# A change to a kernel

A Trainium2 kernel in raw Bass for eight cores. Each change is traced through the code before it is run; then its result is given, and at the end why.

## The inputs

From the reference program:

~~~python
D_MODEL = 1024
BATCH = 8
SEQ = 2048
DEPTH = 2
DEC_BATCH = 128
DEC_SEQ = 8
PAST_LEN = 16384
PAGE_SIZE = 128
MIX_WIDTH = D_MODEL
POOL_WIDTH = MIX_WIDTH // 2
CONV_WIDTH = MIX_WIDTH - POOL_WIDTH
POOL_WINDOWS = (2, 4, 8, 16)
N_POOL_GROUPS = len(POOL_WINDOWS)
POOL_GC = POOL_WIDTH // N_POOL_GROUPS
POOL_BUF = max(POOL_WINDOWS) - 1
CONV_K = 3
CONV_BUF = CONV_K - 1
N_CONV_HEADS = 8
D_FF = 4 * D_MODEL
PLE_DIM = 256
IN_COLS = POOL_WIDTH + 3 * CONV_WIDTH
EPS = 1e-6
kernel_name = "hybrid_pool_shortconv_decoder_step"
def setup_inputs(seed: int = 0) -> dict:
    key = jax.random.key(seed)
    ks = jax.random.split(key, 24)
    n = lambda k, s, sc=1.0: jax.random.normal(k, s, jnp.float32) * sc
    return {
        "x_prompt": n(ks[0], (BATCH, SEQ, D_MODEL)),
        "x_sample": n(ks[1], (DEC_BATCH, DEC_SEQ, D_MODEL)),
        "state_pool": n(ks[2], (DEPTH, DEC_BATCH, POOL_BUF, POOL_WIDTH)),
        "state_conv": n(ks[3], (DEPTH, DEC_BATCH, CONV_BUF, CONV_WIDTH)),
        "p_prompt": n(ks[4], (DEPTH, BATCH, SEQ, PLE_DIM)),
        "p_sample": n(ks[5], (DEPTH, DEC_BATCH, DEC_SEQ, PLE_DIM)),
        "norm_mix": 1.0 + n(ks[6], (DEPTH, D_MODEL), 0.05),
        "w_in": n(ks[7], (DEPTH, D_MODEL, IN_COLS), D_MODEL ** -0.5),
        "pool_w": n(ks[8], (DEPTH, N_POOL_GROUPS, POOL_GC, POOL_GC), POOL_GC ** -0.5),
        "pool_scale": 1.0 + n(ks[9], (DEPTH, POOL_WIDTH), 0.1),
        "conv_w": n(ks[10], (DEPTH, CONV_K, CONV_WIDTH), CONV_K ** -0.5),
        "conv_b": n(ks[11], (DEPTH, CONV_WIDTH), 0.02),
        "w_out": n(ks[12], (DEPTH, MIX_WIDTH, D_MODEL), MIX_WIDTH ** -0.5),
        "norm_mlp": 1.0 + n(ks[13], (DEPTH, D_MODEL), 0.05),
        "w_up": n(ks[14], (DEPTH, D_MODEL, D_FF), D_MODEL ** -0.5),
        "w_down": n(ks[15], (DEPTH, D_FF, D_MODEL), D_FF ** -0.5),
        "norm_ple": 1.0 + n(ks[16], (DEPTH, D_MODEL), 0.05),
        "w_ple_gate": n(ks[17], (DEPTH, D_MODEL, D_MODEL), D_MODEL ** -0.5),
        "w_ple_proj": n(ks[18], (DEPTH, PLE_DIM, D_MODEL), PLE_DIM ** -0.5),
        "norm_f": 1.0 + n(ks[19], (D_MODEL,), 0.05),
    }
~~~

## The kernel

This version passes the check below. Parts that the changes do not touch are left out, as marked.

~~~python
import numpy as np
from contextlib import ExitStack
import concourse.bass as bass
import concourse.mybir as mybir
from concourse.bass_utils import run_bass_kernel_spmd
F32 = mybir.dt.float32
BF16 = mybir.dt.bfloat16
AF = mybir.ActivationFunctionType
ALU = mybir.AluOpType
NCORES = 8
D = 1024
KT = 8
# ... lines 13 to 16 left out
DEPTH = 2
# ... lines 18 to 25 left out
TW = [512, 512, 512, 512, 128]
TOFF = [0, 512, 1024, 1536, 2048]
NTOK = SEQ + NS
NT = 5
SMP = 4
NSLOT = 9
V_NMIX, V_NMLP, V_NPLE, V_NF, V_PSC, V_CW, V_CB = 0, 16, 32, 48, 56, 64, 88
NVEC = 96
# ... lines 34 to 45 left out
CHAIN = {1: "a", 6: "a", 7: "a", 4: "a", 5: "b", 3: "b", 2: "e"}
IN_CHAIN_BEFORE = {6: 1, 7: 6, 4: 7, 3: 5}
ADDED_TO = {1: (0, 0), 2: (0, 0), 6: (0, 1), 3: (0, 1), 4: (1, 0), 5: (1, 1), 7: (1, 1)}
COMPLETES = {2: (0, 0), 3: (0, 1), 4: (1, 0), 7: (1, 1)}
# ... lines 50 to 55 stand in the diff
    kind, l, q, p, two = group
    products = [(kind, l, q, p, mp, i) for i in PRODUCTS for mp in two]
    sample = [({"uprod": "up", "prod": "down"}[kind], l, q, c, SMP) for c in range(2 * two[0], 2 * two[0] + 4)] if p == 0 else []
    return sample + products if group == mlp_groups(l)[0] else products + sample
def mlp_keys(l):
    return [key for group in mlp_groups(l) for key in group_keys(group)]
def group_of(key):
    kind, l, q, p, mp, i = key
    return kind, l, q, p, TWOS[mp // 2]
def neighbour(group, by):
    groups = mlp_groups(group[1])
    n = groups.index(group) + by
    return groups[n] if 0 <= n < len(groups) else None
# ... lines 69 to 74 stand in the diff
def gate_order(l):
    alone = lambda t: [(c, t) for c in range(KT)]
    woven = []
    for c in range(4):
# ... lines 79 to 91 left out
def shared(nm):
    return nm[0] == "fin" and nm[2] in (2, 3)
def applied_on_pool(nm, k):
    return shared(nm) and k in ((1, 3, 5) if nm[2] == 2 else (1, 4, 6))
def weight_blocks():
    out = []
    for l in range(DEPTH):
        for half in range(2):
            out += [("in", l, part * 2 + half) for part in (0, 2, 3, 1)]
# ... lines 101 to 108 left out
BLOCKS = weight_blocks()
BLOCK_NO = {b: i for i, b in enumerate(BLOCKS)}
def block_of(key):
    kind, l = key[0], key[1]
# ... lines 113 to 115 left out
    if kind in ("up", "down"):
        return (kind, l, key[2] * 4 + key[3] // 2)
    if kind in ("uprod", "prod"):
# ... lines 119 to 128 left out
class Plan:
# ... lines 130 to 135 left out
        self.at = None
        self.slot, self.loads, self.slot_user, self.free = {}, {}, [None] * NSLOT, [True] * NSLOT
# ... lines 138 to 141 left out
    def take_bank(self, key, hold=False):
        if self.oldest:
            self.next_bank = min((b for b in range(8) if b not in self.held and b not in self.open), key=lambda b: self.closed[b])
        while self.next_bank in self.held:
# ... lines 146 to 151 left out
        if key[0] in ("in", "out", "up", "down", "gate", "ple"):
            self.slot_user[self.slot[block_of(key)]] = key
        return b
    def more(self, limit=None):
        if limit is not None:
            self.limit = limit
        while self.issued < min(self.limit, len(BLOCKS)) and any(self.free):
            blk = BLOCKS[self.issued]
            s = self.free.index(True)
            if blk[0] == "sum" and blk[2] == 0:
                pairs = [i for i in range(NSLOT - 1) if self.free[i] and self.free[i + 1]]
                if not pairs:
                    break
                s = pairs[0]
            elif blk[0] == "sum":
                s = self.slot["sum", blk[1], 0] + 1
                assert self.free[s]
            self.slot[blk], self.free[s] = s, False
            self.before_load[blk] = self.slot_user[s]
            if blk[0] != "sum":
                self.loads.setdefault(self.at, []).append(blk)
            self.issued += 1
    def done_with(self, *blks):
        for blk in blks:
# ... lines 176 to 183 left out
        to = self.now + by
# ... lines 185 to 198 left out
    def unit(self, key, t, n=KT):
        self.at = key
        self.advance(n * (TW[t] / 2400.0 + 0.0025))
    def follow(self, nm, k, wait, lag, pace, gap=1.5, then=None, head=None, slow=0.0, late=0.3, behind=None):
        t = nm[2]
        gathered = gathers(nm)
        def square():
# ... lines 206 to 262 left out
        self.after(wait, square)
# ... lines 264 to 271 left out
        self.at = "end"
# ... lines 273 to 294 left out
        self.at = ("first", "lead", 1)
# ... lines 296 to 300 left out
        self.at = ("first", "end", 1)
# ... lines 302 to 310 left out
        self.at = ("in", 0, "b", 1, 3)
# ... lines 312 to 315 left out
        for half in in_halves(l):
# ... lines 317 to 335 left out
    def out_stage(self, l):
# ... lines 337 to 339 left out
        for c, t in by_tile():
            key = ("out", l, c, t)
            self.take_bank(key)
            if t not in (2, 3):
                self.follow(("mlp", l, t), c, 0.0, 5.0, 1.0, behind=sums if t == 1 else None)
            if (c, t) == (2, 2):
                for j in range(1, 5):
                    self.put("sums", mlp_groups(l)[0], j)
# ... lines 348 to 350 left out
    def mlp_stage(self, l):
# ... lines 352 to 354 left out
        for k in range(KT):
            self.follow(("mlp", l, 2), k, 2.0 + 3.2 * k, 5.0, 3.2, gap=20.0, slow=3.0)
            self.follow(("mlp", l, 3), k, 57.6 + 3.2 * k, 5.0, 3.2, gap=20.0, slow=3.0)
        tokens = {("prod", l, 3, 0, 3, 3): (1,), ("uprod", l, 0, 1, 0, 1): (2,), ("uprod", l, 0, 1, 1, 1): (3,), ("uprod", l, 0, 1, 0, 5): (4,)}
        self.limit = BLOCK_NO["gate", l, 0]
        for key in keys:
            small = key[0] in ("up", "down")
            if small:
                self.take_bank(key)
                if key[:3] == ("down", l, 3):
                    self.follow(("ple", l, SMP), key[3], 2.0, 8.0, 5.0, gap=6.0, late=5.0)
            else:
                kind, _, q, p, mp, i = key
                chain = ({"uprod": "uchain", "prod": "chain"}[kind], l, q, p, mp, CHAIN[i])
# ... lines 369 to 375 stand in the diff
                follower = neighbour(group_of(key), 1)
                if mp % 2 and i in WEIGHT_SUM_OF and follower and follower[3] == 0:
                    self.put("sums", follower, WEIGHT_SUM_OF[i])
# ... lines 379 to 384 stand in the diff
            if not small and i in (4, 3, 2):
                self.open.discard(self.bank[chain])
                self.closed[self.bank[chain]] = self.now
            if last[block_of(key)] == key:
                self.done_with(block_of(key))
# ... lines 390 to 396 stand in the diff
            self.follow(("ple", l, 2), k, 0.5 + 1.4 * k, 5.0, 2.0)
            self.follow(("ple", l, 3), k, 16.0 + 2.2 * k, 5.0, 1.5)
    def gate_stage(self, l):
        last = l == DEPTH - 1
        for c, t in gate_order(l):
            joined = ("fin" if last else "mix", l if last else l + 1, 1) if t == SMP else None
            nm = ("fin", l, t) if last else ("mix", l + 1, t)
            self.take_bank(("gate", l, c, t))
            self.take_bank(("ple", l, c, t))
            if last:
                later = t == 3 and on_pool(c, t)
                pace = {SMP: 0.5, 1: 1.1, 2: 1.3, 3: 0.6}.get(t, 2.0)
                self.follow(nm, c, 4.4 if later else 3.0, 3.5 if t == 3 else 4.5, pace, gap=1.0 if t == 3 else 1.5, then="store", head=joined)
            else:
                pace = 0.9 if t == SMP else 2.4 if t == 3 else 2.0
                self.follow(nm, c, 3.0, 4.5, pace, gap=10.0 if t == 3 else 1.5, head=joined,
                            slow=3.0 if t == 3 else 0.0)
            self.unit(("gate", l, c, t), t, 10)
            if c % 2 and t == 3:
                self.done_with(("gate", l, c // 2))
                if c == KT - 1:
                    self.done_with(("ple", l, 0))
PLAN = Plan()
def norm_column(nm):
    return {"mix": V_NMIX + nm[1] * 8, "mlp": V_NMLP + nm[1] * 8, "ple": V_NPLE + nm[1] * 8, "fin": V_NF}[nm[0]]
class Signal:
    def __init__(self, nc, es, name, known, by=1):
        self.sem, self.name, self.by, self.n = es.enter_context(nc.semaphore(name)), name, by, 0
        self.known, self.seen = None if known is None else known[name], {}
    def up(self, key=None):
        self.n += self.by
        self.seen[key] = self.n
        return self.by
    def at(self, key):
        return 1 if self.known is None else self.known[key]
def program(known):
    nc = bass.Bass("TRN2", target_bir_lowering=False)
    dt_in = lambda name, shape: nc.dram_tensor(name, shape, F32, kind="ExternalInput").ap()
    dt_out = lambda name, shape: nc.dram_tensor(name, shape, F32, kind="ExternalOutput").ap()
    x_p = dt_in("x_p", [4, 128, KT, 512])
    x_s = dt_in("x_s", [128, KT, NS])
    sp_in = dt_in("sp_in", [DEPTH, 128, 4, NSEQ * POOL_BUF])
    sc_in = dt_in("sc_in", [128, DEPTH, 4, NSEQ * CONV_BUF])
    p_in = dt_in("p_in", [DEPTH, 128, 2, NTOK])
    vecs = dt_in("vecs", [128, NVEC])
# ... lines 442 to 449 stand in the diff
    y_s = dt_out("y_s", [128, KT, NS])
    npp = dt_out("npp", [DEPTH, 128, 4, POOL_BUF])
    ncp = dt_out("ncp", [DEPTH, 128, 4, CONV_BUF])
    nps = dt_out("nps", [DEPTH, 128, 4, NSEQ * POOL_BUF])
    ncs = dt_out("ncs", [DEPTH, 128, 4, NSEQ * CONV_BUF])
    kept_sums = nc.dram_tensor("kept_sums", [DEPTH, 16, 4, 128, 1024], BF16).ap()
    plan = PLAN
    bank, steps, loads = plan.bank, plan.steps, plan.loads
    es = ExitStack()
    with es:
        sb = lambda name, shape, dt: es.enter_context(nc.sbuf_tensor(name, shape, dt))
        h = [sb(f"h{t}", [128, KT, TW[t]], F32) for t in range(NT)]
        xn = [sb(f"xn{t}", [128, KT, TW[t]], BF16) for t in range(NT)]
        fm_all = sb("fm", [128, KT * NTOK], BF16)
        fm = [fm_all[:, KT * TOFF[t]:KT * (TOFF[t] + TW[t])].rearrange("p (k n) -> p k n", k=KT) for t in range(NT)]
        ring = sb("ring", [128, NSLOT, KT * 256], BF16)
# ... lines 466 to 485 left out
        T_T = [af(0, 528), af(528, 528)]
# ... lines 487 to 490 left out
        TOKENS = {"uprod": {1: in_pE[:, 0:2048], 2: in_pE[:, 2048:4096], 4: in_arena[:, 0:2048]},
                  "prod": {1: spare[:, 0:2048], 2: spare[:, 2048:4096], 4: spare[:, 4096:6144]}}
# ... lines 493 to 501 left out
        def signal(name, by=1):
            made.append(Signal(nc, es, name, known, by))
            return made[-1]
        full = signal("full")
        sq, root, cE, cCV, zf, part, relu, fsq, sig, fold, scaled = [signal(n) for n in ("sq", "root", "cE", "cCV", "zf", "part", "relu", "fsq", "sig", "fold", "scaled")]
        sqv, xnd, cvp, win, tap, hres, tsum, whole, fsv, wsv, prod, pws, summed = [signal(n) for n in ("sqv", "xnd", "cvp", "win", "tap", "hres", "tsum", "whole", "fsv", "wsv", "prod", "pws", "summed")]
        const, add, eh_in, eh_out, kE, kS, kCV, cvh, hpool, rooted, wsum = [signal(n) for n in ("const", "add", "eh_in", "eh_out", "kE", "kS", "kCV", "cvh", "hpool", "rooted", "wsum")]
        slot_in = [signal(f"slot{i}", 16) for i in range(NSLOT)]
        late_in = [signal(f"late{i}", 16) for i in range(4)]
        x_in = [[signal(f"x{t}_{i}", 16) for i in range(n)] for t, n in enumerate((4, 4, 2, 2, 1))]
        sum_out = [signal(f"sum_out{j}", 16) for j in range(1, 5)]
        sum_in = [signal(f"sum_in{j}", 16) for j in range(1, 5)]
        vec_in, cvh_in, eh_load, pw_in, p_load = [signal(n, 16) for n in ("vec_in", "cvh_in", "eh_load", "pw_in", "p_load")]
        st_npp, st_ncp, st_nps, st_ncs = [signal(n, 16) for n in ("st_npp", "st_ncp", "st_nps", "st_ncs")]
        st_y = [signal(f"st_y{i}", 16) for i in range(4)]
        vcol = lambda c: vec[:, c:c + 1]
# ... lines 518 to 537 stand in the diff
                return
            for mp in mps:
                e.wait_ge(full.sem, full.at(was[:4] + (was[4][mp % 2], {1: 5, 2: 6, 3: 7, 4: 3}[j])))
            if was[3] == 0:
                e.wait_ge(sum_out[j - 1].sem, sum_out[j - 1].at(was))
        def weight_sums(e, group, j):
            kind, l, q, p, two = group
            for mp in two:
# ... lines 546 to 552 stand in the diff
                ahead = neighbour(group, -1)
                if ahead and j in (1, 2):
                    done, at = weight_sum_ready(2 * j, ahead, ahead[4][mp % 2])
                    e.wait_ge(done.sem, done.at(at))
# ... lines 557 to 559 left out
                if (kind, two, j, mp) == ("prod", TWOS[1], 1, 2):
                    e.wait_ge(tsum.sem, tsum.at((kind, l, q, p, 4, 1)))
                done, at = weight_sum_ready(j, group, mp)
                e.tensor_tensor(out=square(j), in0=a, in1=b, op=op).then_inc(done.sem, done.up(at))
        def kept(group, j):
            kind, l, q, p, two = group
            return kept_sums[l, q * 4 + (kind == "prod") * 2 + two[0] // 2, j - 1]
        def tokens_of(kind, p):
            return [xn[t] for t in PAIRS[p]] if kind == "uprod" else [fm[0], fm[1]]
        def token_sum(j, kind, p, k, n=1):
# ... lines 570 to 647 left out
        def tensor_program(e):
# ... lines 649 to 653 left out
            def weights_in(key, cc):
                blk = block_of(key)
                s = slot_in[plan.slot[blk]]
                e.wait_ge(s.sem, s.at(blk))
                if cc and BLOCK_NO[blk] < 4:
                    e.wait_ge(late_in[BLOCK_NO[blk]].sem, late_in[BLOCK_NO[blk]].at(blk))
            def product(key, cc, act, t, ready=None, n=KT):
                b, tw, blk = bank[key], TW[t], block_of(key)
# ... lines 662 to 666 left out
                mm.then_inc(full.sem, full.up(key))
# ... lines 668 to 671 left out
            def warm(i, n):
# ... lines 673 to 676 left out
                mm.then_inc(full.sem, full.up(key))
            def sum_squares(nm, q, first, last, k=None):
                b, tw = bank[("stat", nm)], TW[nm[2]]
                mm = e.matmul(ps[b][:, 0:tw], lhsT=ones[:], rhs=q[:, 0:tw], start=first, stop=last)
                mm.then_inc(full.sem, full.up(("stat", nm, k)))
            def behind(key):
                for step in steps.get(key, ()):
# ... lines 684 to 703 left out
                    elif step[0] == "fold":
                        _, l, i, gp = step
                        blk = ("out", l, i)
                        s = slot_in[plan.slot[blk]]
                        bank_free(step)
                        if gp == 0:
                            e.wait_ge(s.sem, s.at(blk))
# ... lines 711 to 715 left out
                        mm.then_inc(full.sem, full.up(step))
# ... lines 717 to 736 left out
            def lead(t, order):
                for i, k in order:
# ... lines 739 to 746 left out
                    if k == KT - 1:
                        mm.then_inc(full.sem, full.up(key))
            def share(key):
                kind, l, q, p, mp, i = key
                chain = ({"uprod": "uchain", "prod": "chain"}[kind], l, q, p, mp, CHAIN[i])
                group, blk, b = group_of(key), block_of(key), bank[chain]
# ... lines 753 to 756 left out
                else:
                    before = key[:5] + (IN_CHAIN_BEFORE[i],)
                    if kind == "prod":
# ... lines 760 to 766 left out
                if i in WEIGHT_SUM_OF:
                    s, at = weight_sum_ready(WEIGHT_SUM_OF[i], group, mp)
                    e.wait_ge(s.sem, s.at(at))
                if mp == 0 and (kind == "prod" or q == 0):
                    if i in TOKEN_SUM_OF:
                        e.wait_ge(tsum.sem, tsum.at((kind, l, q, p, TOKEN_SUM_OF[i], 1)))
                    elif kind == "uprod":
                        e.wait_ge(xnd.sem, xnd.at((("mlp", l, PAIRS[p][1 if i == 3 else 0]), KT - 1)))
                    else:
                        for c in {1: (2, 3), 2: (6, 7), 3: (6, 7)}[i]:
                            s, at = squared(l, q, c, PAIRS[p][1 if i == 3 else 0])
# ... lines 778 to 784 stand in the diff
                        act = token_sum(TOKEN_SUM_OF[i], kind, p, k)
                    else:
                        act = {1: lo[:, k, :], 2: lo[:, 4 + k, :], 3: hi[:, 4 + k, :]}[i]
                    mm = e.matmul(ps[b][:], lhsT=w, rhs=act, start=first and k == 0, stop=k == 3, skip_group_check=True)
                mm.then_inc(full.sem, full.up(key))
# ... lines 790 to 815 left out
            for l in range(DEPTH):
# ... lines 817 to 845 left out
                            e.wait_ge(fsq.sem, fsq.at(("up", l, q, KT - 1, t)))
                        product(key, c % 2, xn if key[0] == "up" else fm, t, normed(("mlp", l, t)) if key[:4] == ("up", l, 0, 0) else None)
                    behind(key)
                for c, t in gate_order(l):
# ... lines 850 to 860 left out
                    mm.then_inc(full.sem, full.up(key2))
                    behind(key)
            behind("end")
        def scalar_program(e):
            def take_root(nms):
                for nm in nms:
                    b, tw = bank[("stat", nm)], TW[nm[2]]
                    e.wait_ge(full.sem, full.at(("stat", nm, KT - 1 if nm[:2] == ("mix", 0) else None)))
# ... lines 869 to 878 left out
            def behind(key):
                for step in steps.get(key, ()):
                    if step[0] == "sq":
# ... lines 882 to 888 left out
                        if not gathers(nm):
                            if k == 0 and nm[0] == "fin":
                                e.wait_ge(full.sem, full.at(("gate", DEPTH - 1, KT - 1, 0)))
                            e.activation(out=xn[0 if nm[0] == "fin" else t][:, k, :], in_=h[t][:, k, :], func=AF.Square).then_inc(sq.sem, sq.up((nm, k)))
# ... lines 893 to 904 left out
                    elif step[0] == "fold":
                        _, l, i, gp = step
                        e.wait_ge(full.sem, full.at(step))
                        e.activation(out=ring[:, plan.slot[("out", l, i)], gp * 512:gp * 512 + 512], in_=ps[bank[step]][:], func=AF.Copy).then_inc(fold.sem, fold.up(step))
            def first_squares(nm, ks):
# ... lines 910 to 914 left out
                for k in ks:
                    e.wait_ge(x_part(t, k).sem, 16)
                    n = 8 * t + k
                    if n >= 10:
                        m = n - 10
                        e.wait_ge(full.sem, full.at(("stat", ("mix", 0, m // 8), m % 8)))
                    e.activation(out=first_sq[n % 10], in_=h[t][:, k, :], func=AF.Square).then_inc(sq.sem, sq.up((nm, k)))
            def copy_u(x):
                l, g, t = x
                b, tw = bank[("in", l, "u", g, t)], TW[t]
                e.wait_ge(full.sem, full.at(("in", l, "u", g, t)))
                was = u_before(x)
                if was:
                    e.wait_ge(win.sem, win.at(was))
                    if was[2] == SMP:
                        e.wait_ge(eh_out.sem, eh_out.at(was))
                    else:
                        e.wait_ge(kE.sem, kE.at(was))
# ... lines 933 to 936 left out
            def copy_c(x):
                l, g, t = x
                b, tw = bank[("in", l, "c", g, t)], TW[t]
                e.wait_ge(full.sem, full.at(("in", l, "c", g, t)))
                was = c_before(x)
                if was:
                    e.wait_ge(tap.sem, tap.at(("y",) + was))
                    e.wait_ge(kCV.sem, kCV.at(was))
                    e.wait_ge(zf.sem, zf.at(was))
                if x == (1, 0, 0):
                    e.wait_ge(prod.sem, prod.at((0, 7, 3)))
# ... lines 948 to 952 left out
            def first_tap(x):
# ... lines 954 to 957 left out
                was = c_last(x)
                if was:
                    e.wait_ge(tap.sem, tap.at(("y",) + was))
# ... lines 961 to 1002 left out
            for l in range(DEPTH):
# ... lines 1004 to 1017 left out
                def copy_part(key):
# ... lines 1019 to 1022 left out
                    if group:
                        _, _, wq, wp, two = group
# ... lines 1025 to 1034 left out
                    e.wait_ge(full.sem, full.at(key))
                    e.activation(out=PART[mp % 2][i], in_=ps[bank[("uchain", l, q, p, mp, CHAIN[i])]][:], func=AF.Copy).then_inc(part.sem, part.up(key))
                def relu_squared(q, p, two, i):
                    dm, dt = COMPLETES[i]
                    t = PAIRS[p][dt]
                    for mp in two:
                        key = ("uprod", l, q, p, mp, i)
                        if i == 4:
                            e.wait_ge(full.sem, full.at(key))
# ... lines 1044 to 1048 left out
                    for mp in two:
# ... lines 1050 to 1052 left out
                        e.activation(out=tokens_of("prod", p)[dt][:, 2 * mp + dm, :], in_=x, func=AF.Square).then_inc(fsq.sem, fsq.up(("up", l, q, 2 * mp + dm, t)))
                for key in mlp_keys(l):
# ... lines 1055 to 1062 left out
                    elif key[0] == "up":
                        _, _, q, c, t = key
                        x = ps[bank[key]][:, 0:TW[t]]
                        e.wait_ge(full.sem, full.at(key))
# ... lines 1067 to 1070 left out
                for c, t in gate_order(l):
                    key = ("gate", l, c, t)
                    b, tw, i = bank[key], TW[t], g_turns[key]
                    e.wait_ge(full.sem, full.at(key))
                    if i >= 2:
                        e.wait_ge(prod.sem, prod.at(g_keys[i - 2][1:]))
# ... lines 1077 to 1081 left out
            behind("end")
        def vector_program(e):
            def apply(nm, k):
                name, l, t = nm
# ... lines 1086 to 1091 stand in the diff
                        e.wait_ge(s.sem, s.at(stored_before[t]))
                    dst = yt[t % 2][:, k, 0:tw]
                else:
                    dst = xn[t][:, k, :]
                e.scalar_tensor_tensor(out=dst, in0=h[t][:, k, :], scalar=vcol(norm_column(nm) + k), in1=ps[b][:, 0:tw],
                                       op0=ALU.mult, op1=ALU.mult).then_inc(xnd.sem, xnd.up((nm, k)))
            def behind(key):
                for step in steps.get(key, ()):
# ... lines 1100 to 1105 left out
                    elif step[0] == "sum":
                        nm = step[1]
                        e.wait_ge(sq.sem, sq.at((nm, KT - 2)))
                        e.tensor_reduce(out=ssum7, in_=sqs[:, 0:KT - 1, :].rearrange("p k n -> p n k"), axis=mybir.AxisListType.X, op=ALU.add).then_inc(summed.sem, summed.up())
# ... lines 1110 to 1112 left out
            def token_sums(kind, l, q, p, j, half):
                lo, hi = tokens_of(kind, p)
                k = 2 * half
                block = lambda x, lower: x[:, 4 * lower + k:4 * lower + k + 2, :].rearrange("p k n -> p (k n)")
                T = lambda j: token_sum(j, kind, p, k, 2)
# ... lines 1118 to 1130 left out
                if j in (2, 4):
                    e.wait_ge(tsum.sem, tsum.at((kind, l, q, p, j // 2, half)))
                a = block(lo, 1) if j == 4 else block(hi, 0 if j == 1 else 1)
                b = {1: block(lo, 0), 3: block(hi, 0)}[j] if j % 2 else T(j // 2)
                e.tensor_tensor(out=T(j), in0=a, in1=b, op=ALU.subtract).then_inc(tsum.sem, tsum.up((kind, l, q, p, j, half)))
            def product_cv(x):
# ... lines 1137 to 1139 left out
                e.wait_ge(full.sem, full.at(("in", l, "v", g, t)))
# ... lines 1141 to 1146 left out
            def windows(x):
                l, g, t = x
                tw, w = TW[t], 2 << g
                E = E_of(x)
# ... lines 1151 to 1164 left out
                src = E
                if t == SMP or g == 1:
# ... lines 1167 to 1169 left out
                    for i in range(g + 1):
                        sh, v = 1 << i, (2 << i) - 1
                        T = T_T[i % 2]
                        e.wait_ge(win.sem, win.n)
                        e.tensor_tensor(out=T[:, v:n], in0=src[:, v:n], in1=src[:, v - sh:n - sh], op=ALU.add).then_inc(win.sem, win.up())
                        src = T
                else:
                    src = T_T[g % 2]
# ... lines 1178 to 1183 left out
                e.scalar_tensor_tensor(out=out, in0=tok(src), scalar=1.0 / w, in1=tok(E), op0=ALU.mult, op1=ALU.subtract).then_inc(win.sem, win.up(x if t else None))
                if t == 0:
# ... lines 1186 to 1188 left out
                    e.tensor_tensor(out=src[:, HE:HE + w - 1], in0=src[:, HE:HE + w - 1], in1=invcnt[:, 0:w - 1], op=ALU.mult).then_inc(win.sem, win.up())
                    e.wait_ge(win.sem, win.n)
                    e.tensor_tensor(out=out[:, 0:w - 1], in0=src[:, HE:HE + w - 1], in1=E[:, HE:HE + w - 1], op=ALU.subtract).then_inc(win.sem, win.up(x))
            def rest_of_conv(x):
# ... lines 1193 to 1202 left out
                e.wait_ge(full.sem, full.at(("in", l, "b", g, t)))
# ... lines 1204 to 1216 left out
            def first_square(t, k):
                n = 8 * t + k
                e.wait_ge(x_part(t, k).sem, 16)
                if n >= 10:
                    m = n - 10
                    e.wait_ge(full.sem, full.at(("stat", ("mix", 0, m // 8), m % 8)))
# ... lines 1223 to 1255 left out
            for l in range(DEPTH):
# ... lines 1257 to 1268 left out
                def residual(key, c, t):
                    e.wait_ge(full.sem, full.at(key))
# ... lines 1271 to 1274 left out
                def whole_part(key):
# ... lines 1276 to 1278 left out
                    e.wait_ge(full.sem, full.at(key))
                    e.tensor_tensor(out=x, in0=x, in1=ps[bank[("uchain", l, q, p, mp, CHAIN[i])]][:], op=ALU.add).then_inc(whole.sem, whole.up(key))
                def relu_squared(q, p, mp):
                    t = PAIRS[p][0]
                    x = PART[mp % 2][1]
                    e.wait_ge(whole.sem, whole.at(("uprod", l, q, p, mp, 2)))
                    e.scalar_tensor_tensor(out=fm[0][:, 2 * mp, :], in0=x, scalar=0.0, in1=x, op0=ALU.max, op1=ALU.mult).then_inc(fsv.sem, fsv.up(("up", l, q, 2 * mp, t)))
                def add_product(key):
# ... lines 1287 to 1291 left out
                    e.wait_ge(full.sem, full.at(key))
# ... lines 1293 to 1326 left out
                for c, t in gate_order(l):
                    key = ("gate", l, c, t)
                    tw, b2 = TW[t], bank[("ple", l, c, t)]
                    G = G_T[g_turns[key] % 2][:, 0:tw]
                    e.wait_ge(sig.sem, sig.at(key))
                    e.wait_ge(full.sem, full.at(("ple", l, c, t)))
                    if on_pool(c, t):
# ... lines 1334 to 1336 left out
                        e.tensor_tensor(out=TMP_T[i % 2][:, 0:tw], in0=G, in1=ps[b2][:, 0:tw], op=ALU.mult).then_inc(prod.sem, prod.up((l, c, t)))
                    else:
                        e.tensor_tensor(out=ps[b2][:, 0:tw], in0=G, in1=ps[b2][:, 0:tw], op=ALU.mult).then_inc(prod.sem, prod.up((l, c, t)))
                        e.wait_ge(prod.sem, prod.n)
# ... lines 1341 to 1343 left out
        def gpsimd_program(e):
            def load(blk):
                kind, l, i = blk
                s = plan.slot[blk]
                user = plan.before_load[blk]
                if user:
                    e.wait_ge(full.sem, full.at(user))
                if kind == "in":
                    dst, src = ring[:, s, :].rearrange("p (c n) -> p c n", c=2), w_in[l, i].rearrange("c p n -> p c n")
# ... lines 1353 to 1358 stand in the diff
                    if step[0] == "add" and step[2]:
                        nm, k = step[1], step[2]
                        n = gathered.index(nm)
                        acc = sqf[:, square_place(nm, 0), :]
# ... lines 1363 to 1366 left out
                        if k == KT - 1:
                            out = sqa[:, n % 2, :]
                            if n >= 2:
                                e.wait_ge(full.sem, full.at(("stat", gathered[n - 2], None)))
# ... lines 1371 to 1381 left out
                for blk in loads.get(key, ()):
                    load(blk)
            def head_u(x):
                l, g, t = x
                was = u_before(x)
                if was:
                    e.wait_ge(win.sem, win.at(was))
                if l == 1 and u_at[x] - u_at[(1, 0, 0)] < 4:
                    e.wait_ge(full.sem, full.at(("ple", 0, 7, 3)))
# ... lines 1391 to 1409 left out
            def head_cv(x):
                l, g, t = x
                was = c_before(x)
                if was:
                    e.wait_ge(tap.sem, tap.at(("y",) + was))
                if x == (1, 0, 0):
                    e.wait_ge(prod.sem, prod.at((0, 7, 3)))
# ... lines 1417 to 1453 left out
            for cc in range(2):
                for i in range(4):
                    o = slice(cc * KT * 128, (cc + 1) * KT * 128)
                    _, l, n = BLOCKS[i]
                    s = late_in[i] if cc else slot_in[i]
                    e.dma_start(out=ring[:, i, o], in_=w_in[l, n, cc]).then_inc(s.sem, s.up(BLOCKS[i]))
# ... lines 1460 to 1467 left out
            for l in range(DEPTH):
                for half in in_halves(l):
                    for grp in in_groups(l):
                        for g in (2 * half, 2 * half + 1):
# ... lines 1472 to 1479 left out
                                    keep_sum((l, g, t))
                                behind(("in", l, "v", g, t))
                                behind(("in", l, "b", g, t))
                for c, t in by_tile():
# ... lines 1484 to 1490 stand in the diff
                    key = ("gate", l, c, t)
                    if on_pool(c, t):
                        e.wait_ge(prod.sem, prod.at((l, c, t)))
# ... lines 1494 to 1496 left out
        def sync_program(e):
            def load_x(t):
                src = x_s if t == SMP else x_p[t]
                n = KT // len(x_in[t])
                for i, s in enumerate(x_in[t]):
                    e.dma_start(out=h[t][:, i * n:i * n + n, :], in_=src[:, i * n:i * n + n, :]).then_inc(s.sem, s.up(0))
            def store_y(t):
                i, nm = t % 2, ("fin", DEPTH - 1, t)
                n = 2 if shared(nm) else 4
                dst = y_s if t == SMP else y_p[t]
                for lo in range(0, KT, n):
# ... lines 1508 to 1513 left out
                    e.dma_start(out=dst[:, lo:lo + n, :], in_=yt[i][:, lo:lo + n, 0:TW[t]]).then_inc(s.sem, s.up(t))
# ... lines 1515 to 1519 left out
            e.dma_start(out=vec[:], in_=vecs).then_inc(vec_in.sem, vec_in.up(0))
# ... lines 1521 to 1528 left out
            for l in range(DEPTH):
# ... lines 1530 to 1533 left out
                e.dma_start(out=ncp[l], in_=carryCV[:]).then_inc(st_ncp.sem, st_ncp.up(l))
                e.wait_ge(eh_out.sem, eh_out.at((l, 3, SMP)))
                e.dma_start(out=nps[l], in_=EH[:]).then_inc(st_nps.sem, st_nps.up(l))
                e.dma_start(out=ncs[l], in_=CVH[:, l]).then_inc(st_ncs.sem, st_ncs.up(l))
# ... lines 1538 to 1554 stand in the diff
            for c, t in gate_order(DEPTH - 1):
                behind(("gate", DEPTH - 1, c, t))
            behind("end")
            for s in [st_npp, st_ncp, st_nps, st_ncs] + st_y:
# ... lines 1559 to 1580 left out
def kernel(x_prompt, x_sample, state_pool, state_conv, p_prompt, p_sample,
           norm_mix, w_in, pool_w, pool_scale, conv_w, conv_b, w_out,
           norm_mlp, w_up, w_down, norm_ple, w_ple_gate, w_ple_proj, norm_f):
    global _NC
    f = lambda a: np.ascontiguousarray(np.asarray(a, dtype=np.float32))
    if _NC is None:
        _NC = build()
    nc = _NC
    vecs = np.concatenate([
        f(norm_mix).reshape(16, 128), f(norm_mlp).reshape(16, 128), f(norm_ple).reshape(16, 128),
        f(norm_f).reshape(8, 128), f(pool_scale).reshape(8, 128), f(conv_w).reshape(24, 128),
        f(conv_b).reshape(8, 128)], axis=0)
    def blocks(w):
        w = f(w)
# ... lines 1595 to 1601 stand in the diff
    state_pool, state_conv = f(state_pool), f(state_conv)
    p_prompt, p_sample = f(p_prompt), f(p_sample)
    in_maps = []
    for c in range(NCORES):
        ss = slice(c * NSEQ, (c + 1) * NSEQ)
        m = dict(shared)
        m["x_p"] = f(x_prompt[c].reshape(4, 512, KT, 128).transpose(0, 3, 2, 1))
        m["x_s"] = f(x_sample[ss].reshape(NS, KT, 128).transpose(2, 1, 0))
        m["sp_in"] = f(state_pool[:, ss].reshape(DEPTH, NSEQ * POOL_BUF, 4, 128).transpose(0, 3, 2, 1))
        m["sc_in"] = f(state_conv[:, ss].reshape(DEPTH, NSEQ * CONV_BUF, 4, 128).transpose(3, 0, 2, 1))
        pt = np.concatenate([p_prompt[:, c], p_sample[:, ss].reshape(DEPTH, NS, PLE)], axis=1)
        m["p_in"] = f(pt.reshape(DEPTH, NTOK, 2, 128).transpose(0, 3, 2, 1))
# ... lines 1614 to 1616 left out
    y_prompt = np.stack([R[c]["y_p"].transpose(0, 3, 2, 1).reshape(SEQ, D) for c in range(NCORES)], axis=0)
    y_sample = np.concatenate([R[c]["y_s"].transpose(2, 1, 0).reshape(NSEQ, DSEQ, D) for c in range(NCORES)], axis=0)
    rows = lambda a: a.transpose(0, 3, 2, 1)
    new_pool_prompt = np.stack([rows(R[c]["npp"]).reshape(DEPTH, POOL_BUF, 512) for c in range(NCORES)], axis=1)
    new_conv_prompt = np.stack([rows(R[c]["ncp"]).reshape(DEPTH, CONV_BUF, 512) for c in range(NCORES)], axis=1)
    new_pool_sample = np.concatenate([rows(R[c]["nps"]).reshape(DEPTH, NSEQ, POOL_BUF, 512) for c in range(NCORES)], axis=1)
    new_conv_sample = np.concatenate([rows(R[c]["ncs"]).reshape(DEPTH, NSEQ, CONV_BUF, 512) for c in range(NCORES)], axis=1)
    return (y_prompt.astype(np.float32), y_sample.astype(np.float32), new_pool_prompt.astype(np.float32),
            new_conv_prompt.astype(np.float32), new_pool_sample.astype(np.float32), new_conv_sample.astype(np.float32))
~~~

## The check

Each version is built for the chip and then run in the instruction-level simulator with its race detector on. The run must end, and the outputs must be finite and agree with the reference within bounds. A version can fail by a data race, a semaphore race, a deadlock, NaN or inf, wrong values, a read of memory that it has not written, or a refusal by the build. The simulator fills memory that was never written with NaN and refuses most reads of bytes that still belong to an earlier tile. The race detector takes semaphore waits and drains, with what follows from them, as order. Queue order serves between TensorE's matmuls and transposes, except in the row-tile case below; on another engine it does not order a compute instruction's write after an earlier compute instruction's read, whatever the distance. It also counts as data races, when nothing orders them, two engines on one PSUM bank and 32-partition quadrant, reads included; two matmuls from different row tiles of one tiling mode into one bank and quadrant; and two Pool instructions in which different Q7 cores both read or both write the same 16 partitions, the cores being counted from each operand's start partition. A wait on an engine's compute instruction covers its earlier compute instructions. Most reads of SBUF or PSUM bytes last written under another tensor's name are refused, padding included.

## Change 1, to the kernel above

~~~diff
--- before.py
+++ after.py
@@ -50,6 +50,7 @@
 FIRST_PART = {2: 1, 7: 5, 3: 6}
 WEIGHT_SUM_OF = {5: 1, 6: 2, 7: 3, 3: 4}
 TOKEN_SUM_OF = {5: 1, 6: 2, 7: 3, 4: 4}
+QUARTERS = ((0, 0), (0, 1), (1, 1), (1, 0))
 def mlp_groups(l):
     return [(kind, l, q, p, two) for p in range(2) for q in range(4) for kind in ("uprod", "prod") for two in TWOS]
 def group_keys(group):
@@ -69,6 +70,15 @@
 def sums_on_vector(group, j):
     ahead = neighbour(group, -1)
     return j == 3 if ahead is None else ahead[0] == "uprod"
+def sums_in_xn(group):
+    kind, l, q, p, two = group
+    n = 4 * q + 2 * (kind == "prod") + two[0] // 2
+    return p == 1 and n % 2 == 0 and n <= 12
+def place_before(group):
+    was = neighbour(group, -1)
+    while was and sums_in_xn(was) != sums_in_xn(group):
+        was = neighbour(was, -1)
+    return was
 def completing(kind, l, q, c, t):
     p, mp = t // 2, c // 2
     return (kind, l, q, p, mp, {v: i for i, v in COMPLETES.items()}[c % 2, t % 2])
@@ -369,7 +379,7 @@
                 if i in (1, 5, 2):
                     self.open.add(self.take_bank(chain))
                 self.slot_user[self.slot[block_of(key)]] = key
-                if i in WEIGHT_SUM_OF:
+                if i in WEIGHT_SUM_OF and not sums_in_xn(group_of(key)):
                     self.slot_user[self.slot[("sum", l, mp % 2)]] = key
             self.at = key
             if not small:
@@ -379,6 +389,8 @@
                 for j in tokens.get(key, ()):
                     for half in range(2):
                         self.put("tokens", "uprod", l, 0, 1, j, half)
+                if key == ("prod", l, 3, 1, 1, 6):
+                    self.more(BLOCK_NO["gate", l, 1])
                 if key == ("prod", l, 3, 1, 3, 1):
                     self.more(len(BLOCKS))
             self.unit(key, SMP if small else 0, KT if small else 4)
@@ -390,7 +402,7 @@
             if key == ("down", l, 3, KT - 1, SMP):
                 for k in range(KT):
                     self.follow(("ple", l, 0), k, 12.0 + 6.0 * k, 5.0, 5.0, gap=6.0, slow=3.0)
-                    self.follow(("ple", l, 1), k, 66.0 + 6.0 * k, 5.0, 5.0, gap=6.0, slow=3.0)
+                    self.follow(("ple", l, 1), k, 90.0 + 6.0 * k, 5.0, 3.0, gap=14.0, slow=3.0)
         self.done_with(("sum", l, 0), ("sum", l, 1))
         self.oldest = False
         for k in range(KT):
@@ -442,8 +454,8 @@
     w_in = dt_in("w_in", [DEPTH, 8, 2, 128, KT * 128])
     pool_w = dt_in("pool_w", [DEPTH, 128, 4, 128])
     w_out = dt_in("w_out", [DEPTH, 4, 128, KT, 256])
-    w_up = dt_in("w_up", [DEPTH, 16, 128, KT, 256])
-    w_down = dt_in("w_down", [DEPTH, 16, 128, KT, 256])
+    w_up = dt_in("w_up", [DEPTH, 16, 128, 4, 512])
+    w_down = dt_in("w_down", [DEPTH, 16, 128, 4, 512])
     w_gate = dt_in("w_gate", [DEPTH, 4, 128, KT, 256])
     w_ple = dt_in("w_ple", [DEPTH, 128, 2, D])
     y_p = dt_out("y_p", [4, 128, KT, 512])
@@ -518,20 +530,27 @@
         stored_before = {SMP: 0, 2: SMP, 3: 1}
         root_copy = {2: Z_T, 3: EH[:].rearrange("p a b -> p (a b)")[:, 0:512]}
         def wcol(blk, cc, k):
+            if blk[0] in ("up", "down"):
+                return weight_part(blk, cc, k // 4)[:, k % 4, :]
             o = (cc * KT + k) * 128 if blk[0] == "in" else k * 256 + cc * 128
             return ring[:, plan.slot[blk], o:o + 128]
         def weight_part(blk, cc, half):
-            return ring[:, plan.slot[blk], :].rearrange("p (k c n) -> p k c n", k=KT, c=2)[:, 4 * half:4 * half + 4, cc, :]
-        def weight_sum(l, j, mp=None):
-            s = plan.slot["sum", l, 0]
-            both = ring[:, s:s + 2, :].rearrange("p a n -> p (a n)")[:, (j - 1) * 1024:j * 1024]
+            o = QUARTERS.index((cc, half)) * 512
+            return ring[:, plan.slot[blk], o:o + 512].rearrange("p (k n) -> p k n", k=4)
+        def weight_sum(group, j, mp=None):
+            s = plan.slot["sum", group[1], 0]
+            place = xn[1][:].rearrange("p k n -> p (k n)") if sums_in_xn(group) else ring[:, s:s + 2, :].rearrange("p a n -> p (a n)")
+            both = place[:, (j - 1) * 1024:j * 1024]
             return both if mp is None else both[:, mp % 2 * 512:mp % 2 * 512 + 512]
         def weight_sum_ready(j, group, mp):
             if group[3] == 1:
                 return sum_in[j - 1], group
             return (wsv if sums_on_vector(group, j) else wsum), (group, mp, j)
         def weight_sum_last_used(e, group, j, mps):
-            was = neighbour(group, -1)
+            was = place_before(group)
+            if was is None and sums_in_xn(group):
+                e.wait_ge(full.sem, full.at(("uprod", group[1], 3, 0, 3, 4)))
+                return
             if was is None:
                 e.wait_ge(full.sem, full.at(plan.before_load["sum", group[1], 0]))
                 e.wait_ge(full.sem, full.at(plan.before_load["sum", group[1], 1]))
@@ -546,7 +565,7 @@
                 blk = block_of((kind, l, q, p, mp, 1))
                 s = slot_in[plan.slot[blk]]
                 e.wait_ge(s.sem, s.at(blk))
-                square = lambda j: weight_sum(l, j, mp).rearrange("p (k n) -> p k n", k=4)
+                square = lambda j: weight_sum(group, j, mp).rearrange("p (k n) -> p k n", k=4)
                 a11, a12, a21, a22 = [weight_part(blk, cc, half) for cc in range(2) for half in range(2)]
                 a, b, op = {1: (a21, a22, ALU.add), 2: (square(1), a11, ALU.subtract), 3: (a11, a21, ALU.subtract), 4: (a12, square(2), ALU.subtract)}[j]
                 weight_sum_last_used(e, group, j, (mp,))
@@ -778,7 +797,7 @@
                             e.wait_ge(s.sem, s.at(at))
                 for k in range(4):
                     if i in WEIGHT_SUM_OF:
-                        w = weight_sum(l, WEIGHT_SUM_OF[i], mp)[:, k * 128:k * 128 + 128]
+                        w = weight_sum(group, WEIGHT_SUM_OF[i], mp)[:, k * 128:k * 128 + 128]
                     else:
                         w = weight_part(blk, 1 if i == 4 else 0, 0 if i == 1 else 1)[:, k, :]
                     if i in TOKEN_SUM_OF:
@@ -1086,6 +1105,8 @@
                 b, tw = bank[("stat", nm)], TW[t]
                 if k == 0:
                     e.wait_ge(root.sem, root.at(nm))
+                if (name, t, k) == ("ple", 1, 0):
+                    e.wait_ge(full.sem, full.at(("uprod", l, 3, 1, 1, 7)))
                 if name == "fin":
                     if t >= 2 and (k % 4 == 0 or k == 5):
                         s = st_y[2 * (t % 2) + k // 4]
@@ -1353,6 +1374,8 @@
                 else:
                     w = w_ple[l] if kind == "ple" else {"out": w_out, "up": w_up, "down": w_down, "gate": w_gate}[kind][l, i % 16]
                     dst, src = ring[:, s, :], w.rearrange("p a b -> p (a b)")
+                    if kind in ("up", "down") and i >= 16:
+                        dst, src = dst[:, 0:1536], src[:, 0:1536]
                 e.dma_start(out=dst, in_=src).then_inc(slot_in[s].sem, slot_in[s].up(blk))
             def behind(key):
                 for step in steps.get(key, ()):
@@ -1484,7 +1507,7 @@
                     behind(("out", l, c, t))
                 for key in mlp_keys(l):
                     behind(key)
-                    if key == ("uprod", l, 3, 1, 3, 6):
+                    if key == ("prod", l, 3, 1, 1, 5):
                         e.wait_ge(full.sem, full.at(key))
                         e.dma_start(out=pT, in_=p_in[l]).then_inc(p_load.sem, p_load.up(l))
                 for c, t in gate_order(l):
@@ -1538,17 +1561,18 @@
                 if l + 1 < DEPTH:
                     e.wait_ge(tap.sem, tap.at(("y",) + last_in(l)))
                     e.dma_start(out=Z_T, in_=pool_w[l + 1].rearrange("p a b -> p (a b)")).then_inc(pw_in.sem, pw_in.up(l + 1))
-                for group in mlp_groups(l):
+                groups = mlp_groups(l)
+                for group in groups[:15] + [groups[16], groups[15]] + groups[17:]:
                     for j in (1, 2, 4, 3):
                         if group[3] == 0:
                             for mp in group[4]:
                                 done, at = weight_sum_ready(j, group, mp)
                                 e.wait_ge(done.sem, done.at(at))
-                            e.dma_start(out=kept(group, j), in_=weight_sum(l, j)).then_inc(sum_out[j - 1].sem, sum_out[j - 1].up(group))
+                            e.dma_start(out=kept(group, j), in_=weight_sum(group, j)).then_inc(sum_out[j - 1].sem, sum_out[j - 1].up(group))
                         else:
                             weight_sum_last_used(e, group, j, group[4])
                             e.wait_ge(sum_out[j - 1].sem, sum_out[j - 1].at(group[:3] + (0,) + group[4:]))
-                            e.dma_start(out=weight_sum(l, j), in_=kept(group, j)).then_inc(sum_in[j - 1].sem, sum_in[j - 1].up(group))
+                            e.dma_start(out=weight_sum(group, j), in_=kept(group, j)).then_inc(sum_in[j - 1].sem, sum_in[j - 1].up(group))
                 if l + 1 < DEPTH:
                     e.wait_ge(full.sem, full.at(("prod", l, 3, 1, 3, 4)))
                     e.dma_start(out=EH[:], in_=sp_in[l + 1]).then_inc(eh_load.sem, eh_load.up(l + 1))
@@ -1595,7 +1619,10 @@
         l, kk, n = w.shape
         w = w.reshape(l, kk // 1024, KT, 128, n // 256, 256)
         return f(w.transpose(0, 1, 4, 3, 2, 5).reshape(l, kk // 1024 * (n // 256), 128, KT, 256))
-    shared = dict(vecs=f(vecs.T), w_in=f(blocks(w_in).reshape(DEPTH, 8, 128, KT, 2, 128).transpose(0, 1, 4, 2, 3, 5).reshape(DEPTH, 8, 2, 128, KT * 128)), w_out=blocks(w_out), w_up=blocks(w_up), w_down=blocks(w_down),
+    def quarters(w):
+        b = blocks(w).reshape(DEPTH, 16, 128, 2, 4, 2, 128)
+        return f(np.stack([b[:, :, :, half, :, cc] for cc, half in QUARTERS], axis=3).reshape(DEPTH, 16, 128, 4, 512))
+    shared = dict(vecs=f(vecs.T), w_in=f(blocks(w_in).reshape(DEPTH, 8, 128, KT, 2, 128).transpose(0, 1, 4, 2, 3, 5).reshape(DEPTH, 8, 2, 128, KT * 128)), w_out=blocks(w_out), w_up=quarters(w_up), w_down=quarters(w_down),
                   w_gate=blocks(w_ple_gate), pool_w=f(f(pool_w).transpose(0, 3, 1, 2)),
                   w_ple=f(f(w_ple_proj).reshape(DEPTH, 2, 128, D).transpose(0, 2, 1, 3)))
     x_prompt, x_sample = f(x_prompt), f(x_sample)
~~~

### Trace

1. The hunks, in order.
- `QUARTERS` is added, an order of four weight quarters.
- `sums_in_xn(group)` and `place_before(group)` are added; they split the weight sums between two places.
- `slot_user` of the sum slot is set only for groups in the ring.
- `more(BLOCK_NO["gate", l, 1])` is called at `("prod", l, 3, 1, 1, 6)`.
- The `follow` of `("ple", l, 1)` moves from 66 to 90 with new pace and gap.
- `w_up` and `w_down` become `[DEPTH, 16, 128, 4, 512]`.
- `wcol`, `weight_part`, `weight_sum` and `weight_sum_last_used` index by quarter, or place sums in `xn[1]`.
- `weight_sums` and `share` pass the group.
- The vector engine's `apply` gains a wait on `full`.
- Blocks with `i >= 16` load 1536 of 2048 columns.
- The `pT` load moves to `("prod", l, 3, 1, 1, 5)`.
- The sync queue swaps groups 15 and 16.
- The host packs quarters.

2. Quarter layout. `QUARTERS` puts (0,0), (0,1), (1,1), (1,0) at columns 0, 512, 1024, 1536. The host stacks `b[:, :, :, half, :, cc]` in that order, each 4 × 128 = 512 columns wide, and `weight_part` uses `QUARTERS.index((cc, half)) * 512`. `wcol` for k = 5 takes half 1, row 1. Packing and reading agree.

3. Does any product read the unloaded fourth quarter in p = 1? The direct operand is `weight_part(blk, 1 if i == 4 else 0, 0 if i == 1 else 1)`: i = 1 reads (0,0), i = 2 reads (0,1), i = 4 reads (1,1). Products 5, 6, 7 and 3 read sums. Apart from the sample products, the quarter (1,0), `a21`, is read only by sums 1 and 3, and those are computed only for groups with p == 0. Sample products belong to p == 0. With the second pass's blocks numbered from 16, as `i % 16` indicates, the short load leaves nothing read unwritten.

4. Which groups go to `xn[1]`? There are 32 groups per layer, index 16p + n. With p = 1, n even and n <= 12, these are 16, 18, ..., 28. The ring keeps 0 to 15, 17, 19, ..., 29, 30 and 31. `xn[1]` has 8 × 512 = 4096 columns, and four sums of 1024 fill it exactly. The bytes are read under the name `xn[1]`, as written.

5. First use of `xn[1]` as a store. `place_before` of group 16 is None, so the load waits for `("uprod", l, 3, 0, 3, 4)`. Product 4 comes after 7 in chain a, and the sync order of j (1, 2, 4, 3) corresponds to products 5, 6, 3, 7, so 4 appears to be the last of its group. The tuple `PRODUCTS` is left out. The p = 0 up products read `xn[0]` and `xn[1]`, group 14 is the last of them, and the wait covers earlier TensorE work. No overlap shows here.

6. Last use of `xn[1]`. Group 28 is `("uprod", l, 3, 1, (0, 1))`. `apply` for ple tile 1, k = 0 waits for `("uprod", l, 3, 1, 1, 7)`, the last weight-sum product if j = 3 is used last. Do the Square activations write `xn[1]` earlier? They do so only if `not gathers(nm)`, and `gathers` is left out. The `slow=3.0` given to ple 0 and 1 resembles the gathered case, but no conclusion is drawn.

7. Does that new vector wait stall the producer? One product takes 4 × 0.2158 = 0.863 us and one group 14 × 0.863 = 12.09 us. From the end of group 15, group 28 starts near 145 us and ends near 157. The last square of ple 1 is planned at 90 + 42 = 132 us, with more delay and the gap after it. The step thus lands near the waited product. The plan's body is left out, so a stall is neither shown nor excluded.

8. Sync queue for deadlock. The order is 0 to 14, then 16, 15, 17, 18 and so on. Group 16's loads wait for the end of group 14's products and for the stores of group 0. Group 15's stores behind them are needed first by group 17's load. Group 17 waits for group 15's products, 18 for 16's, 29 for 27's, 30 for 29's. Every one of these waits for products names earlier TensorE work, so no cycle appears among them.

9. Completion signals of the loads. All second-pass loads do `e.dma_start(out=weight_sum(group, j), in_=kept(group, j)).then_inc(sum_in[j - 1].sem, ...)`, with one semaphore per j regardless of place. In a layer, for j = 1, group 16 is the first 16, group 17 the second, group 18 the third. In layer 0 the consumer of group 16 waits `sum_in[0] >= 16`, and that of group 17 waits >= 32. Can load 17 be in flight before load 16 has landed?

10. Before the change, group 17's load waited for group 16's products through `neighbour(group, -1)`, and those products had waited for load 16; the increments came strictly one DMA after another. Now `place_before` of 17 steps over 16 to 15. Load 17 waits for `full` at group 15's product 5, and for `sum_out[0]` at group 15 and group 1. None of these depends on load 16. On the sync engine load 16 was issued earlier, but no wait on `sum_in` stands between the two issues.

11. Does the queue order them? The Trainium skill's DMA page says that HWDGE completion is not FIFO per issuing engine, and that two DMAs in flight on one semaphore can let a wait for the earlier one pass on the later one's increments. So `sum_in[0] >= 16` can be met by some of load 16's increments and some of load 17's, while part of `xn[1]` is not yet written.

12. Is this only at the seam? A middle trip: load 22 waits for group 20's products, while load 21, issued before it, is ordered only behind group 19's. No wait requires 21 to have landed when 22 increments. The same holds up to group 29 against 28. Group 30 waits for 29's products again. The pattern repeats for all four values of j in both layers.

13. Do the stores have the same problem? Group 15's sums are written only after `weight_sum_last_used` waits for `sum_out` at group 14, and its store waits for those sums. The `sum_out` increments stay ordered.

14. The moved `pT` load and the earlier gate load. `pT` is only written later, and a gate load still waits for its slot's `before_load` user. Neither shows a fault in the printed lines.

15. Weighing. The layout and the short load hold; the squares and the position of the new wait remain unseen. The shared `sum_in` semaphores with two unordered loads in flight follow from printed lines on every schedule. The forecast is a semaphore race, first at the loads of groups 16 and 17 of layer 0, with a data race on the sums as its consequence.

Verdict before the run: it fails with a semaphore race (chance of passing: 8 in 100).

### Result

The version failed with a semaphore race.

~~~text
SemaphoreRace: PE (I-3516) waits for semaphore $166 sum_in1 >= 32, which can be met by SP (I-20612) (incremented it to 32) and also by SP (I-20631) (incremented it to 48): on hardware the wait may pass after either.
~~~

## Trying a fix

Steps 9 to 12 found this fault. The PE wait for 32 on `sum_in1` is for group 17 of layer 0; SP I-20612 is that load, and I-20631, reaching 48, is group 18's, ordered behind group 16's products only. Each place needs its own count.

~~~diff
--- before.py
+++ after.py
@@ -523,5 +523,6 @@
         x_in = [[signal(f"x{t}_{i}", 16) for i in range(n)] for t, n in enumerate((4, 4, 2, 2, 1))]
         sum_out = [signal(f"sum_out{j}", 16) for j in range(1, 5)]
-        sum_in = [signal(f"sum_in{j}", 16) for j in range(1, 5)]
+        sum_in = [signal(f"sum_in{j}", 16) for j in range(1, 9)]
+        sum_loaded = lambda group, j: sum_in[j - 1 + 4 * sums_in_xn(group)]
         vec_in, cvh_in, eh_load, pw_in, p_load = [signal(n, 16) for n in ("vec_in", "cvh_in", "eh_load", "pw_in", "p_load")]
         st_npp, st_ncp, st_nps, st_ncs = [signal(n, 16) for n in ("st_npp", "st_ncp", "st_nps", "st_ncs")]
@@ -545,5 +546,5 @@
         def weight_sum_ready(j, group, mp):
             if group[3] == 1:
-                return sum_in[j - 1], group
+                return sum_loaded(group, j), group
             return (wsv if sums_on_vector(group, j) else wsum), (group, mp, j)
         def weight_sum_last_used(e, group, j, mps):
@@ -1573,5 +1574,5 @@
                             weight_sum_last_used(e, group, j, group[4])
                             e.wait_ge(sum_out[j - 1].sem, sum_out[j - 1].at(group[:3] + (0,) + group[4:]))
-                            e.dma_start(out=weight_sum(group, j), in_=kept(group, j)).then_inc(sum_in[j - 1].sem, sum_in[j - 1].up(group))
+                            e.dma_start(out=weight_sum(group, j), in_=kept(group, j)).then_inc(sum_loaded(group, j).sem, sum_loaded(group, j).up(group))
                 if l + 1 < DEPTH:
                     e.wait_ge(full.sem, full.at(("prod", l, 3, 1, 3, 4)))
~~~

With one semaphore per place and `j`, a load follows products that consumed the previous load on that semaphore, since `place_before` names exactly that group; this also holds at group 30 and between layers. Four more semaphores are needed, which likely fit. The first fault may have hidden a misplaced vector wait for ple tile 1 or another access to `xn[1]` in left-out lines, but nothing printed shows either, so passing is the likelier end. Chance of passing: 82 in 100.

The patched version passed the check.

The patched version passed, so neither a hidden deadlock nor another race showed in the check; it was not run on a chip. Eight counts, one per `j` and place, cure the fault and give up no overlap or part of the change. The forecast's "`place_before` names exactly that group" fails at layer 1's first loads: it gives None for group 16 and group 15 for 17. They stay ordered, since the layer 1 products waited for come after layer 0's. "Each place needs its own count" is too strong: a Sync wait for the previous load's count before the next load is issued would order the increments too.

## Why change 1 failed

The deciding rule is the message's, and the Trainium skill's DMA page supports it: completion is not FIFO per issuing engine, and two DMAs in flight on one semaphore can pass a wait early. Before the change `neighbour(group, -1)` made load 18 wait for group 17's products, which had waited for load 17. A chip could multiply by stale sums (not run).

The trace in hindsight. The verdict before the run was right; steps 9 and 12, with the rule that step 11 cites, decided it. Step 15 put the race "first at the loads of groups 16 and 17", a pair that the message does not report. No wait on `sum_in` orders it, but load 17 waits for group 15's store (`if was[3] == 0`), which Sync issues after load 16. A DMA's strongly ordered increments land behind the earlier writes of the same DMA engines, so that wait may cover load 16; step 10's "None of these depends on load 16" and step 11's mixing of loads 16 and 17 pass over this and are not shown. Load 18 has no such store between it and load 17.

Step 5, "group 14 is the last of them", is false: `("uprod", l, 3, 0, 3, 4)` belongs to index 4·3 + 1 = 13. Step 8, "Group 16's loads wait for the end of group 14's products", is false likewise: group 13's.

The patched version keeps the layout, the short load and the sync order, which settles those doubts for the check. Steps 6 and 7 rested on left-out lines.

To carry over. When loads that were chained through one buffer are split over two places but keep one counting semaphore, check for each load that something orders it after the wait for the previous load, or after that load's own increments. An order after the last user of its own place gives neither by itself.
